# A change to a kernel

A Trainium2 kernel in raw Bass. Each change is traced through the code before it is run; then its result is given, and at the end why.

## The inputs

From the reference program:

~~~python
D_MODEL = 1024
BATCH = 1
SEQ = 128
DEPTH = 1
DEC_BATCH = 1
DEC_SEQ = 512
PAST_LEN = 128
GRID_W = 64
RMS_EPS = 1e-6
DN_HEADS = 8
DN_DK = 128
DN_DV = 128
DN_WK = DN_HEADS * DN_DK
DN_WV = DN_HEADS * DN_DV
DN_CONV = 3
DN_CHUNK = 64
NA_HEADS = 8
NA_HD = 64
NA_W = NA_HEADS * NA_HD
NA_KR = 8
NA_KC = 16
NA_QCB = 16
NA_SLAB = 32
NA_NCB = GRID_W // NA_QCB
FFN_HIDDEN = -(-8 * D_MODEL // (3 * 256)) * 256
OFF_Z = 2 * DN_WK + DN_WV
OFF_BETA = OFF_Z + DN_WV
OFF_A = OFF_BETA + 2 * DN_HEADS
OFF_NA = OFF_A + 2 * DN_HEADS
OFF_GATE = OFF_NA + 3 * NA_W
N_IN = OFF_GATE + 2 * D_MODEL
kernel_name = 'hybrid_deltanet_natten_dit_step'
_drawn_inputs = setup_inputs
def setup_inputs(seed: int = 0) -> dict:
    key = jax.random.key(seed)
    ks = jax.random.split(key, 26)
    f32 = jnp.float32
    D = D_MODEL
    def nrm(k, shape, s):
        return jax.random.normal(k, shape, f32) * s
    dt = jnp.exp(jax.random.uniform(ks[13], (DEPTH, 2, DN_HEADS), f32, math.log(1e-3), math.log(1e-1)))
    return {
        'x_prompt': nrm(ks[0], (BATCH, SEQ, D), 1.0),
        'x_sample': nrm(ks[1], (DEC_BATCH, DEC_SEQ, D), 1.0),
        'c': nrm(ks[2], (DEC_BATCH, D), 1.0),
        'cache_na_k': nrm(ks[3], (DEC_BATCH, DEPTH, PAST_LEN, NA_HEADS, NA_HD), 1.0),
        'cache_na_v': nrm(ks[4], (DEC_BATCH, DEPTH, PAST_LEN, NA_HEADS, NA_HD), 1.0),
        'state_dn': nrm(ks[5], (DEC_BATCH, DEPTH, 2, DN_HEADS, DN_DK, DN_DV), DN_DK ** -0.5),
        'c_ctx': nrm(ks[6], (D,), 1.0),
        'w_ada': nrm(ks[7], (DEPTH, D, 6 * D), 0.5 * D ** -0.5),
        'b_ada': nrm(ks[8], (DEPTH, 6 * D), 0.02),
        'norm1_g': 1.0 + nrm(ks[9], (DEPTH, D), 0.02),
        'w_in': nrm(ks[10], (DEPTH, D, N_IN), D ** -0.5),
        'dn_conv': nrm(ks[11], (DEPTH, DN_CONV, 2 * DN_WK + DN_WV), DN_CONV ** -0.5),
        'dn_a_log': jnp.log(jax.random.uniform(ks[12], (DEPTH, 2, DN_HEADS), f32, 1.0, 16.0)),
        'dn_dt_bias': dt + jnp.log(-jnp.expm1(-dt)),
        'dn_norm_g': 1.0 + nrm(ks[14], (DEPTH, DN_DV), 0.02),
        'w_pa': nrm(ks[15], (DEPTH, DN_WV, D), DN_WV ** -0.5),
        'na_qnorm_g': 1.0 + nrm(ks[16], (DEPTH, NA_HD), 0.02),
        'na_knorm_g': 1.0 + nrm(ks[17], (DEPTH, NA_HD), 0.02),
        'na_rpb': nrm(ks[18], (DEPTH, NA_HEADS, 2 * NA_KR - 1, 2 * NA_KC - 1), 0.1),
        'w_pb': nrm(ks[19], (DEPTH, NA_W, D), NA_W ** -0.5),
        'w_out': nrm(ks[20], (DEPTH, D, D), D ** -0.5),
        'norm2_g': 1.0 + nrm(ks[21], (DEPTH, D), 0.02),
        'ffn_w1': nrm(ks[22], (DEPTH, D, FFN_HIDDEN), D ** -0.5),
        'ffn_w3': nrm(ks[23], (DEPTH, D, FFN_HIDDEN), D ** -0.5),
        'ffn_w2': nrm(ks[24], (DEPTH, FFN_HIDDEN, D), FFN_HIDDEN ** -0.5),
    }
def setup_inputs(seed=0):
    import zlib
    import numpy as np
    out = dict(_drawn_inputs(seed))
    spreads = {}
    factors = {'cache_na_k': 5.32,
     'cache_na_v': 3.913,
     'state_dn': 6.653,
     'dn_norm_g': 26.873,
     'na_qnorm_g': 8.0,
     'na_knorm_g': 8.21,
     'na_rpb': 64.0,
     'norm2_g': 8.0}
    for name, (base, spread) in spreads.items():
        noise = np.random.default_rng([zlib.crc32(name.encode()), seed]).standard_normal(out[name].shape)
        drawn = base * np.exp(spread * noise) if base else spread * noise
        out[name] = jnp.asarray(drawn.astype(out[name].dtype))
    for name, factor in factors.items():
        out[name] = (out[name] * factor).astype(out[name].dtype)
    return out
~~~

## The kernel

This version passes the check below. Parts that the changes do not touch are left out, as marked.

~~~python
from contextlib import ExitStack
import numpy as np
import concourse.bass as bass
from concourse import mybir
F32 = mybir.dt.float32
F32R = mybir.dt.float32r
ACT = mybir.ActivationFunctionType
ALU = mybir.AluOpType
AX = mybir.AxisListType
ds = bass.ds
P = 128
D = 1024
KD = D // P
CTX, LAT = 128, 512
TOK = LAT + CTX
NT = TOK // P
CT = LAT // P
EPS = 1e-6
H, DK = 8, 128
U = 2 * NT
# ... lines 21 to 23 left out
NA_H, NA_D = 8, 64
# ... lines 25 to 29 left out
GRID_W, ROWS = 64, 8
KR, KC = 8, 16
RPB = (2 * KR - 1) * (2 * KC - 1)
NEG = -1e30
NG, EG, NEG_EG, EK, GL, BETA = range(6)
NPRM = 6
LEVELS = (16,)
LE, GE, GT, LT, ID, ONE = range(6)
NSQ = 6
PAIRS = GT
def shape_constants():
# ... lines 41 to 53 left out
    for cb in range(GRID_W // KC):
        q = cb * KC + np.arange(P)[:, None] % KC
        key = (cb - 1) * KC + np.arange(3 * KC)[None]
        first = np.clip(q - KC // 2, 0, GRID_W - KC)
        window[:, cb] = np.where((key >= first) & (key < first + KC), 0.0, NEG)
    return squares.reshape(P, -1), levels.reshape(P, -1), window.reshape(P, -1)
class Steps:
    def __init__(self, sem, names):
        self.sem, self.names, self.at = sem, names, {n: i + 1 for i, n in enumerate(names)}
        assert len(self.at) == len(names), names
        self.n, self.next, self.owed = len(names), 0, 0
    def done(self, ins, name):
        assert self.names[self.next % self.n] == name, (self.names[self.next % self.n], name)
        ins.then_inc(self.sem, 1 + self.owed)
        self.next, self.owed = self.next + 1, 0
    def pass_to(self, name):
        while self.names[self.next % self.n] != name:
            self.next, self.owed = self.next + 1, self.owed + 1
# ... lines 72 to 79 left out
    def value(self, turn, name):
        return (turn + 1) * self.n + self.at[name]
    def after(self, name):
        return self.at[name]
def wait_apart(e, passed, *waits):
    values = [value if isinstance(value, int) else e.to_reg(value) for _, value in waits]
    e.wait_ge(passed, 1)
# ... lines 87 to 93 stand in the diff
    for s in range(NT):
        if s:
            names += [f"ks {s} {d}" for d in "fb"]
        names += [f"y {s} {d}" for d in "fb"]
# ... lines 98 to 104 stand in the diff
            names += [f"qs {s} {d}" for d in "fb"]
        names += [f"v {s} {d}" for d in "fb"]
        names += ["hi 6"] + [f"state {d}" for d in "fb"] if not s else []
    return names + ["silu q", "silu k", "square", "silu z", "silu v", "o square", "o norm", "norm"]
NE, NE_LAST = 3, 7
# ... lines 110 to 114 left out
STRIPS = {"first": (0, "k", 1, "v", "z", 2), "mid": ("q", 0, "k", 1, "v", "z", 2), "last": (0, 1, 2, 3, 4, 5, "z", 6)}
# ... lines 116 to 122 left out
def dve_steps():
# ... lines 124 to 131 stand in the diff
        names += [f"conv {n}" for n in CONV_AT[s][0]]
        names += ["lo 6"] if s == NT - 1 else []
        names += [f"S {s} {d}" for d in "fb"] if 0 < s < NT - 1 else []
# ... lines 135 to 138 left out
UNITS = [(p, hh, c) for p in range(KP) for c in range(NT) for hh in range(2)]
G = len(UNITS)
PAIRS_OF_HEADS = G // 2
def key_tiles(c):
    if c == CT:
        return [], 3 * P, (3 * P, 4 * P)
    first, last = max(c - 1, 0), min(c + 1, CT - 1)
    at = P if last - first == 1 else 0
# ... lines 147 to 249 left out
def act_ff_steps():
    names = ["up 0 0", "A21 1", "up 0 1", "A22 1", "A11 1", "A12 1", "A11 2", "A21 2", "silu 0", "T1", "T2", "A12 2", "A22 2", "T3", "T4"]
    names += ["silu 1", "A11 3", "S1 3", "S2 3", "silu 2", "A12 3", "S3 3", "S4 3", "A22 3"]
    late = ["B11 2", "D1 2"]
    for n in range(FIRST, LAST + 1):
        kind, what = TURNS[n]
        if kind == "up":
# ... lines 257 to 264 left out
            else:
                names += [f"D2 {n}", f"S3 {n + 1}", f"B21 {n}", f"D3 {n}", f"B22 {n}", f"S4 {n + 1}", f"A22 {n + 1}", f"D4 {n}"]
                late = []
# ... lines 268 to 276 left out
def dve_ff_steps():
    names = ["up 0 0", "A21 1", "up 0 1", "A22 1", "A11 1", "A12 1", "t gate", "t up", "A11 2", "A21 2", "sum T1", "sum T3", "sum T2", "sum T4"]
    names += ["hid 0", "A12 2", "A22 2", "T1", "T2", "hid 1", "A11 3", "T3", "S1 3", "S2 3", "hid 2", "A12 3", "S3 3", "T4", "S4 3", "A22 3", "sum D1 2"]
    soon, late = [], ["B11 2", "D1 2"]
    for n in range(FIRST, LAST + 1):
        more = [f"{o} {n + 1}" for o in OPERANDS] if n < LAST else []
        w = dict(zip(OPERANDS, more))
        if TURNS[n][0] == "up":
# ... lines 285 to 288 left out
            if even(n):
                names += [w["S2"], f"hid {n}", f"sum D1 {n}", *AT_HIDDEN.get(n, ()), w["S3"], w["S4"], w["A22"]]
                soon, late = [], [f"B11 {n}", f"D1 {n}"]
            elif TURNS[n + 1][0] == "up":
                names += [f"sum D2 {n}", f"sum D3 {n}", w["S2"], f"hid {n}", f"D2 {n}", f"sum D4 {n}", w["S3"], w["S4"], w["A22"]]
                soon, late = [f"D3 {n}", f"B22 {n}"], [f"B21 {n}", f"D4 {n}"]
            else:
                names += [f"sum D2 {n}", f"sum D3 {n}", f"hid {n}"]
                soon, late = [], []
# ... lines 298 to 305 left out
        for done, o in second if TURNS[n][1][1] == 1 else usual:
# ... lines 307 to 315 left out
def build(nc, A):
    top = ExitStack()
    with top:
        def sb(name, shape, stack=top, dtype=F32):
            return stack.enter_context(nc.sbuf_tensor(name, shape, dtype))
        def sem(name):
            return top.enter_context(nc.semaphore(name))
# ... lines 323 to 326 left out
        sq_c = sb("sq_c", [P, NSQ, P])
        lv_c = sb("lv_c", [P, 2 * len(LEVELS) + 2, 32])
        cols = sb("cols", [P, 160])
# ... lines 330 to 339 left out
        ps = top.enter_context(nc.psum_tensor("ps", [P, 8, 512], F32))
# ... lines 341 to 346 left out
        IDN = sq_c[:, ID, :]
# ... lines 348 to 353 left out
        PAIR = 2 * P
# ... lines 355 to 383 left out
        mods_mm = sem("mods_mm")
# ... lines 385 to 391 stand in the diff
        ba_turned = sem("ba_turned")
        ba_act = sem("ba_act")
        ba_dve = sem("ba_dve")
# ... lines 395 to 401 stand in the diff
        prm_done = sem("prm_done")
# ... lines 403 to 405 left out
        raw = {k: sem(f"raw_{k}") for k in "qkv"}
        ld_e = sem("ld_e")
        strip_e = sem("strip_e")
# ... lines 409 to 414 stand in the diff
        st_S = sem("st_S")
        slot = {"q": 0, "k": 1, "v": 2, "z": 3}
        pe_dn = Steps(sem("pe_dn"), pe_steps())
        act_dn = Steps(sem("act_dn"), act_steps())
        dve_dn = Steps(sem("dve_dn"), dve_steps())
# ... lines 420 to 482 left out
        rpb_rows_dram = nc.dram_tensor("rpb_rows_dram", (KC, NA_H * (2 * KR - 1) * 3 * KC), F32)
# ... lines 484 to 489 left out
        WH = [WAH_r[:, (2 + i) * D:(3 + i) * D].rearrange("p (k c) -> p k c", k=KD) for i in range(2)]
# ... lines 491 to 496 left out
        rows = sb("rows", [P, 2, P], start)
# ... lines 498 to 501 left out
        alog = sb("alog", [P, 2 * H], start)
        dtb = sb("dtb", [P, 2 * H], start)
# ... lines 504 to 509 left out
        diag = rstd[:, :].rearrange("p (t c) -> p t c", t=NT)
# ... lines 511 to 514 left out
        gcr = xinf[0:40, 3840:3840 + TOK]
# ... lines 516 to 518 left out
        dn = work.enter_context(ExitStack())
# ... lines 520 to 528 stand in the diff
        Sc = sb("Sc", [P, 2, P], dn)
        rv = sb("rv", [P, 4, P], dn)
# ... lines 531 to 536 stand in the diff
        Pc, Pc_r = sb_rounded("Pc", [P, U, 32], dn)
        taps = sb("taps", [P, 3, 3], dn)
        nrm = sb("nrm", [P, 2, NT], dn)
# ... lines 540 to 547 left out
        L32, Lown = Pc, Yc[:, :, 0:16]
# ... lines 549 to 558 left out
        conv = sb("conv", [P, 3, TOK + 4], dn)
        msk = sb("msk", [P, 2, P], dn)
        X64 = sb("X64", [P, NT, 64], dn)
        XT = sb("XT", [P, U, P], dn)
# ... lines 563 to 577 left out
        GQ, GK = 140, 141
# ... lines 579 to 622 left out
        late = top.enter_context(ExitStack())
# ... lines 624 to 661 left out
        def blocks_of(flat, at, n=KD // 2):
# ... lines 663 to 720 left out
        def wide(w):
# ... lines 722 to 728 left out
        def typed(t, lo=0, n=NT):
            return t.rearrange("p (d t) c -> p d t c", d=2)[:, :, lo:lo + n, :]
        @block.sync
        def _(e):
            squares_in = A["squares"].rearrange("p (a b) -> p a b", b=P)
            e.dma_start(sq_c[:, ID:ONE + 1, :], squares_in[:, ID:ONE + 1, :]).then_inc(ld_const, 16)
            for t in range(NT):
                src = A["x_sample"][0, t * P:(t + 1) * P, :] if t < CT else A["x_prompt"][0]
# ... lines 737 to 745 left out
            def ada_in(i):
                for j in range(2):
                    for kind in range(2):
                        src = w_ada[:, 4 * j:4 * j + 4, kind * D + i * PAIR:kind * D + (i + 1) * PAIR]
                        e.dma_start(WP[i][:, 4 * j:4 * j + 4, kind * PAIR:(kind + 1) * PAIR], src).then_inc(ld_wp[i][j], 16)
# ... lines 751 to 757 left out
            e.dma_start(wba[:, :, :], w_in[:, :, OFF_BETA:OFF_BETA + 4 * H]).then_inc(ld_wba, 16)
# ... lines 759 to 770 stand in the diff
            def decay_rows(h):
                e.dma_start(GCB[:, :, :], gc_dram.rearrange("(d h) c -> h d c", d=2)[ds(h, 1), :, :].rearrange("o d c -> (o d) c").partition_broadcast(P)).then_inc(ld_gc, 16)
# ... lines 773 to 775 left out
            def extra_in(h, j):
                e.wait_ge(strip_e, h * NE + (j + 1))
                e.dma_start(WE, w_in[:, :, ds(OFF_NA + EXT[h * NE + j] * P, P)]).then_inc(ld_e, 16)
            def extra_store(h, j):
                e.wait_ge(e_out, h * NE + (j + 2))
# ... lines 781 to 793 left out
            def ada_second(h):
                e.wait_ge(pe_dn.sem, pe_dn.value(h, "ada half"))
                e.dma_start(WA, w_ada[:, :, ds((18 + h * 4) * P, 2 * P)]).then_inc(ld_wa[1], 16)
            def rows_out(h):
                e.wait_ge(act_dn.sem, act_dn.value(h, "ada rows"))
                for j in range(4):
                    e.dma_start(heads_rows[32 * j + 2 * h:32 * j + 2 * h + 2, :], arow[32 * j:32 * j + 2, :]).then_inc(rows_kept, 16)
            def states_out(h):
# ... lines 802 to 807 stand in the diff
                else:
                    e.wait_ge(strip["q"], h + 2)
                    e.dma_start(LASTW[0], w_in[:, :, ds(OFF_NA + EXT[(h + 1) * NE] * P, P)]).then_inc(ld_w["q"], 16)
                extra_in(h, 1)
                extra_store(h, 0)
# ... lines 813 to 818 stand in the diff
                if strips_after_next:
# ... lines 820 to 824 left out
                else:
                    e.wait_ge(strip_e, (h + 1) * NE + 1)
                    e.dma_start(LASTW[1], w_in[:, :, ds(OFF_NA + EXT[(h + 1) * NE + 1] * P, P)]).then_inc(ld_e, 16)
# ... lines 828 to 830 left out
                strip_in(kind, 1)
# ... lines 832 to 839 stand in the diff
            e.dma_start(rpb_dram[0:1, 32 + NA_H * RPB:], zrow[:, :]).then_inc(rpb_pad, 16)
            e.dma_start(rpb_dram[0:1, 32:32 + NA_H * RPB], A["na_rpb"][0].rearrange("h a b -> (h a b)").unsqueeze(0)).then_inc(rpb_pad, 16)
            e.wait_ge(cum_mm, 1)
            e.dma_start(sq_c[:, PAIRS, :], A["squares"][:, NSQ * P:(NSQ + 1) * P]).then_inc(ld_pairs, 16)
# ... lines 844 to 849 left out
            for r in range(ROWS):
                src = rpb_rows_dram[:, :].rearrange("c (h x) -> c h x", h=NA_H)[:, :, (KR - 1 - r) * 3 * KC:(KR - 1 - r + ROWS) * 3 * KC]
# ... lines 852 to 855 left out
            last = H - 1
# ... lines 857 to 873 left out
            def bias_in(p, hh):
                e.dma_start(bias[:, hh, :, :].rearrange("p r x -> p (r x)"), rpb_table_dram[:, 2 * p + hh, :]).then_inc(ld_bias[hh], 16)
# ... lines 876 to 878 left out
            extra_store(last, 0)
            last_strip(1)
# ... lines 881 to 886 stand in the diff
                e.dma_start(f0[:, j, :], ext_dram[KP * j:KP * j + 1, :, :].rearrange("o p c -> p (o c)")).then_inc(ld_f0, 16)
            extra_store(last, 2)
# ... lines 889 to 895 left out
            e.wait_ge(pe_dn.sem, pe_dn.value(last, "Y6"))
            e.wait_ge(dve_dn.sem, dve_dn.value(last, "Y6"))
# ... lines 898 to 912 left out
            e.wait_ge(pool_dn.sem, pool_dn.value(last, "A"))
# ... lines 914 to 984 left out
            def wait(steps, name):
                e.wait_ge(steps.sem, steps.after(name))
# ... lines 987 to 1034 left out
        def _(e):
# ... lines 1036 to 1114 left out
            first, second = range(0, KD // 2), range(KD // 2, KD)
# ... lines 1116 to 1168 left out
            for d, t in ((0, CT), (1, CT), *((d, t) for d in range(2) for t in range(CT))):
                dst = ps[:, (5, 7)[d], t * P:(t + 1) * P] if t < CT else ps[:, 6, (2 + d) * P:(3 + d) * P]
# ... lines 1171 to 1174 left out
            for d in range(2):
                for t in range(NT):
                    dst = ps[32 * d:32 * d + H, t // CT, (t % CT) * P:(t % CT + 1) * P]
# ... lines 1178 to 1193 left out
            for k in range(KD):
# ... lines 1195 to 1202 left out
                    pe_dn.done(m, "norm")
# ... lines 1204 to 1210 stand in the diff
                    e.wait_ge(steps.sem, steps.value(turn, name))
                fill = [(kind, k) for kind in STRIPS[part][:-2] for k in range(KD)]
# ... lines 1213 to 1235 left out
                def sums_free(kind):
                    if kind == "z" and more:
                        e.wait_ge(raw["v"], h + 2)
                    elif kind == "z":
                        e.wait_ge(e_out, h * NE + NE_LAST)
                    elif kind == order[0]:
                        if part == "first":
                            e.wait_ge(gc_out, 1)
# ... lines 1244 to 1251 stand in the diff
                def taken_out(of):
                    if isinstance(of, str):
                        e.wait_ge(raw[of], h + 2)
                    else:
                        e.wait_ge(e_out, h * NE + (of + 2))
                def filler(queue, n):
                    for _ in range(min(n, len(queue))):
                        kind, k = queue.pop(0)
                        if k == 0:
                            sums_free(kind)
                        strip_mm(kind, k)
                gaps = ("P4", "turn P4", "Y4", "turn Y4", "P5", "turn P5", "Y5", "turn Y5", "P6", "Y6", "scan", "first")
                before = dict(zip(gaps, {
                    "first": (12, 0, 3, 1, 1, 1, 1, 0, 2, 1, 1, 1),
                    "mid": (12, 2, 2, 2, 2, 2, 2, 1, 3, 2, 1, 1),
# ... lines 1267 to 1286 stand in the diff
                        m = e.matmul(ps[g:g + 32, 5, r:r + P], one[:, u, :], other[:, u, :], start=True, stop=True, skip_group_check=True)
                    pe_dn.done(m, f"{name} wide")
# ... lines 1289 to 1292 left out
                for n in (4, 5):
                    filler(fill, before[f"P{n}"])
                    wait(dve_dn, f"X{n - 1}")
                    wait(act_dn, "L diag" if n < 5 else "L pairs")
                    if n == 4:
# ... lines 1298 to 1304 stand in the diff
                    turn_wide(f"P{n}")
                    filler(fill, before[f"Y{n}"])
                    wait(dve_dn, f"XT{n - 1}")
                    if n < 5:
                        wait(dve_dn, f"P{n}")
                    else:
                        wait(act_dn, "P5")
# ... lines 1312 to 1319 left out
                wait_apart(e, vec_out, (act_dn.sem, act_dn.value(h, "Y5")), (dve_dn.sem, dve_dn.value(h, "Y5")))
                for u in (t + d * NT for t in range(NT) for d in range(2)):
                    lo, hi, d = (0, 64, 0) if u < NT else (64, 0, 1)
# ... lines 1323 to 1326 left out
                wait_apart(e, vec_out, (act_dn.sem, act_dn.value(h, "P6")), (dve_dn.sem, dve_dn.value(h, "P6")))
                for u in (t + d * NT for t in range(NT) for d in range(2)):
                    lo, hi, d = (0, 64, 0) if u < NT else (64, 0, 1)
# ... lines 1330 to 1337 left out
                for s in range(NT):
                    tile = ((CT, CT), (0, 3), (1, 2), (2, 1), (3, 0))[s]
                    if s:
                        for d in range(2):
                            if s > 1:
                                wait(dve_dn, f"S {s - 1} {'fb'[d]}")
                            for w in range(2):
                                m = e.matmul(ps[:, 2 + d, w * P:(w + 1) * P], kq[:, tile[d], w, :], S[:, d, :], start=True, stop=True, skip_group_check=True)
                            pe_dn.done(m, f"ks {s} {'fb'[d]}")
                        filler(zfill, 1)
                    for d in range(2):
# ... lines 1349 to 1355 stand in the diff
                        u = d * NT + tile[d]
                        wait(act_dn, f"v {s} {'fb'[d]}")
                        if s:
                            wait(dve_dn, f"o {s - 1} {'fb'[d]}")
                        if s == 1:
                            wait(act_dn, f"state {'fb'[d]}")
# ... lines 1362 to 1366 left out
                def turn_o():
                    wait(act_dn, "silu z")
                    wait(dve_dn, "o normed")
                    for t in range(NT):
                        dst = ps[:, 0, t * P:(t + 1) * P] if t < CT else ps[:, 1, 0:P]
# ... lines 1372 to 1409 left out
            def wait(steps, name):
                e.wait_ge(steps.sem, steps.after(name))
# ... lines 1412 to 1717 left out
        def _(e):
# ... lines 1719 to 1769 left out
            ada_out_row(3)
# ... lines 1771 to 1777 stand in the diff
            e.wait_ge(ba_mm, 1)
# ... lines 1779 to 1785 left out
            e.activation(sp[:, 2, :, :], sp[:, 1, :, :], ACT.Exp, scale=-1.0).then_inc(ba_act, 1)
# ... lines 1787 to 1789 left out
            def silu(kind, turn):
# ... lines 1791 to 1810 left out
            def decay(turn):
# ... lines 1812 to 1820 left out
            for n in range(6):
                kind, d = (EG, EG, EK, EK, GL, GL)[n], n % 2
                src = ps[:, 4, n * 40:(n + 1) * 40].rearrange("p (t h) -> p t h", h=H)
# ... lines 1824 to 1850 left out
                e.wait_ge(pe_dn.sem, pe_dn.value(h - 1, "kq"))
                e.wait_ge(pool_dn.sem, pool_dn.value(h - 1, "A"))
# ... lines 1853 to 1865 left out
            def head(h, part):
                more = part != "last"
                def wait(steps, name, turn=h):
                    e.wait_ge(steps.sem, steps.value(turn, name))
                def big(at):
# ... lines 1871 to 1875 left out
                    src = raw_of(part, kind) if kind is not None else W[:, slot["q"], :, :]
                    dst = big_of(part, kind, first_of(h)) if kind is not None else WH[first_of(h + 1)]
# ... lines 1878 to 1892 left out
                big("2")
# ... lines 1894 to 1909 stand in the diff
                    wait(pe_dn, f"{name} wide")
# ... lines 1911 to 1922 left out
                wait(pe_dn, "ada half")
                e.wait_ge(rows_kept, h * 4 * 16)
                act_dn.done(e.activation(arow[:, 0:2 * P], ps[:, 4, 0:2 * P], ACT.Copy), "ada half")
                if part != "first":
                    strip_out(1)
                wide_out("Y4", "Y4")
# ... lines 1929 to 1934 stand in the diff
                strip_out(2)
                wide_out("Y5", "Y5 wide")
                wait(pe_dn, "Y5")
                act_dn.done(e.activation(Yc[:, :, :], ps[:, 6, 0:U * 32].rearrange("p (u c) -> p u c", u=U), ACT.Copy), "Y5")
                wait(pe_dn, "ada rows")
                act_dn.done(e.activation(arow[:, 2 * P:4 * P], ps[:, 4, 0:2 * P], ACT.Copy), "ada rows")
                big("5")
                wait(pe_dn, "P6")
# ... lines 1943 to 1998 left out
                if not more:
# ... lines 2000 to 2003 left out
                    of_heads = ps[:, 7, 272:272 + 8 * H].rearrange("p (s h c) -> p h s c", s=4, c=2)
# ... lines 2005 to 2011 stand in the diff
# ... lines 2012 to 2018 left out
# ... lines 2019 to 2025 stand in the diff
                    e.wait_ge(pe_na.sem, pe_na.after("sums c 0"))
                    act_na.done(e.activation(ss0[:, :, LAT:TOK], both_kinds(4), ACT.Ln, bias=epsc[:, 0:1], scale=1.0 / NA_D), "ln 0")
# ... lines 2028 to 2058 left out
            e.wait_ge(pool_dn.sem, pool_dn.value(H - 1, "A"))
            e.wait_ge(st_S, 16 * 2 * H + 32)
            pa_hi_of(1)
            def wait(steps, name):
                e.wait_ge(steps.sem, steps.after(name))
# ... lines 2064 to 2144 left out
            def wait(steps, name):
                e.wait_ge(steps.sem, steps.after(name))
# ... lines 2147 to 2320 left out
        def _(e):
# ... lines 2322 to 2391 left out
            exact_h(7)
# ... lines 2393 to 2399 stand in the diff
            e.memset(raws[:, :, 2 + TOK:4 + TOK], 0.0).then_inc(zero_done, 1)
            def taps_of(h):
                ctap = cols[:, CONV:CONV + 72].rearrange("p (t j h) -> p t j h", t=3, j=3)
                dve_dn.done(e.tensor_copy(taps[:, :, :], ctap[:, :, :, ds(h, 1)].rearrange("p t j o -> p t (j o)")), "taps")
# ... lines 2404 to 2409 left out
                    e.wait_ge(dve_dn.sem, dve_dn.value(turn, "taps"))
# ... lines 2411 to 2419 left out
                dve_dn.done(e.tensor_copy(prm[:, :, :], params[:, ds(h, 1), :, :].rearrange("p o k u -> p (o k) u")), "prm")
# ... lines 2421 to 2432 left out
            taps_of(0)
# ... lines 2434 to 2440 stand in the diff
            e.tensor_tensor(sp[:, 0, :, :], logits[:, :, 2 * H:4 * H], dtb[:, :].unsqueeze(1).to_broadcast([P, NT, 2 * H]), ALU.add).then_inc(ba_dve, 1)
# ... lines 2442 to 2446 left out
            e.tensor_tensor(sp[:, 2, :, :], sp[:, 3, :, :], sp[:, 1, :, :], ALU.add).then_inc(ba_dve, 1)
# ... lines 2448 to 2462 left out
            for u in range(U):
# ... lines 2464 to 2466 left out
                src = ps[:, (5, 7)[d], t * P:(t + 1) * P] if t < CT else ps[:, 6, (2 + d) * P:(3 + d) * P]
# ... lines 2468 to 2474 left out
            e.tensor_scalar(params[:, :, BETA, :], params[:, :, BETA, :], 1.0, None, ALU.add).then_inc(prm_done, 1)
# ... lines 2476 to 2478 left out
            dve_dn.pass_to("prm")
            prm_of(0)
# ... lines 2481 to 2487 stand in the diff
            def head(h, part):
                more = part != "last"
                def wait(steps, name, turn=h):
                    e.wait_ge(steps.sem, steps.value(turn, name))
                def done(m, name):
                    dve_dn.done(m, name)
# ... lines 2494 to 2545 left out
                done(e.tensor_tensor(Xc[:, :, :].rearrange("p u (b c) -> p u b c", b=2), X16.rearrange("p (u c) -> p u c", u=U).unsqueeze(2).to_broadcast([P, U, 2, 16]), own16, ALU.mult), "X3")
                def turn_x(n):
                    wait(dve_dn, f"X{n}")
                    for q in range(4):
# ... lines 2550 to 2555 stand in the diff
                small("3")
                wait(pe_dn, "Y4")
                done(e.tensor_tensor(Xc[:, :, :], Xc[:, :, :], ps[:, 6, 0:U * 32].rearrange("p (u c) -> p u c", u=U), ALU.add), "X4")
# ... lines 2559 to 2561 left out
                e.tensor_copy(X64[32:64, 0:NT, 32:64], Xc[32:64, 0:NT, :])
                e.tensor_copy(X64[64:96, 0:NT, 0:32], Xc[64:96, NT:U, :])
                done(e.tensor_copy(X64[96:128, 0:NT, 32:64], Xc[96:128, NT:U, :]), "X64")
# ... lines 2565 to 2570 stand in the diff
                e.transpose(XT[0:32, 0:NT, 32:64], Yc[32:64, 0:NT, :])
                e.transpose(XT[64:96, 0:NT, 96:128], Yc[96:128, 0:NT, :])
                e.transpose(XT[32:64, NT:U, 0:32], Yc[0:32, NT:U, :])
                done(e.transpose(XT[96:128, NT:U, 64:96], Yc[64:96, NT:U, :]), "XT64")
                small("5")
                wait(pe_dn, "P6")
                done(e.tensor_copy(P6c[0:64, 0:NT, :], ps[0:64, 6, 0:NT * 64].rearrange("p (u c) -> p u c", u=NT)), "P6")
                small("z")
                wait(pe_dn, "Y6")
                done(e.tensor_copy(XT[64:128, NT:U, 0:64], ps[64:128, 3, 0:NT * 64].rearrange("p (u c) -> p u c", u=NT)), "Y6")
                if more:
                    taps_of(h + 1)
# ... lines 2583 to 2589 stand in the diff
                            conv_piece(name, h)
                        else:
                            dve_dn.leave_out(f"conv {name}")
                if not more:
                    dve_dn.leave_out("taps")
                for s in range(NT):
                    tile = ((CT, CT), (0, 3), (1, 2), (2, 1), (3, 0))[s]
                    if s:
# ... lines 2598 to 2605 stand in the diff
                    for d in range(2):
                        u = d * NT + tile[d]
                        if 0 < s < NT - 1:
                            wait(pe_dn, f"av {s} {'fb'[d]}")
                            if s > 1:
                                wait(dve_dn, f"S {s - 1} {'fb'[d]}")
                            else:
                                e.wait_ge(ld_S, 32 * (h + 1))
                            done(e.scalar_tensor_tensor(S[:, d, :], S[:, d, :], prm[:, GL, u:u + 1], ps[:, (5, 7)[d], P:2 * P], ALU.mult, ALU.add), f"S {s} {'fb'[d]}")
# ... lines 2615 to 2657 left out
            def wait(steps, name):
                e.wait_ge(steps.sem, steps.after(name))
# ... lines 2660 to 2701 left out
            def minimum(g):
                p, hh, c = UNITS[g]
# ... lines 2704 to 2709 left out
                add = bm[:, hh, c if c < CT else 0, lo:hi]
# ... lines 2711 to 2801 left out
            def wait(steps, name):
                e.wait_ge(steps.sem, steps.after(name))
# ... lines 2804 to 3099 left out
                def wait(steps, name, turn=h):
                    e.wait_ge(steps.sem, steps.value(turn, name))
# ... lines 3102 to 3105 left out
                pool_dn.done(e.tensor_tensor(typed(AT[:, :, :]), kqs[:, :, 1, :].unsqueeze(1).to_broadcast([P, 2, NT, P]), typed(dtm[:, :, :]), ALU.mult), "A")
# ... lines 3107 to 3115 left out
            e.wait_ge(pe_dn.sem, pe_dn.value(H - 1, "Y6"))
            e.wait_ge(dve_dn.sem, dve_dn.value(H - 1, "Y6"))
# ... lines 3118 to 3137 left out
            def wait(steps, name):
                e.wait_ge(steps.sem, steps.after(name))
# ... lines 3140 to 3165 left out
def kernel(**inputs):
# ... lines 3167 to 3171 left out
    A = {n: nc.dram_tensor("in_" + n, a.shape, mybir.dt.from_np(a.dtype), kind="ExternalInput").ap() for n, a in arrays.items()}
    for name, shape in _OUTS:
        A[name] = nc.dram_tensor("out_" + name, shape, F32, kind="ExternalOutput").ap()
# ... lines 3175 to 3177 left out
~~~

## The check

Each version is built for the chip and then run in the instruction-level simulator with its race detector on. The run must end, and the outputs must be finite and agree with the reference within bounds. A version can fail by a data race, a semaphore race, a deadlock, NaN or inf, wrong values, a read of memory that it has not written, or a refusal by the build. The simulator fills memory that was never written with NaN and refuses most reads of bytes that still belong to an earlier tile.

## Change 1, to the kernel above

~~~diff
--- before.py
+++ after.py
@@ -87,7 +87,7 @@
     for (sem, _), value in zip(waits, values):
         e.wait_ge(sem, value)
 def pe_steps():
-    names = ["turn k v"]
+    names = []
     for n in (4, 5):
         names += [f"P{n} wide"] + (["ada half"] if n == 4 else []) + [f"P{n}", f"Y{n} wide"] + (["ada rows"] if n == 5 else []) + [f"Y{n}"]
     names += ["P6", "Y6"]
@@ -98,7 +98,7 @@
         names += [f"av {s} {d}" for d in "fb"]
     return names + ["norm", "kq", "turn o"]
 def act_steps():
-    names = ["kq", "L32", "L diag", "hi 1", "hi 2", "L pairs", "kd", "v rows", "hi 2 late", "P4", "hi 3", "ada half", "Y4", "hi 4", "P5 wide", "P5", "Y5 wide", "Y5", "ada rows", "hi 5", "P6", "hi z", "decay", "Y6"]
+    names = ["kq", "L32", "L diag", "hi 1", "hi 2", "L pairs", "hi 2 late", "P4", "hi 3", "ada half", "Y4", "hi 4", "kd", "P5 wide", "P5", "Y5 wide", "Y5", "ada rows", "hi 5", "P6", "hi z", "decay", "Y6"]
     for s in range(NT):
         names += ["hi 7"] if s == NT - 1 else []
         if s:
@@ -124,8 +124,8 @@
     names = ["L", "L32", "X one", "L32 turned", "L own", "L16", "L16 turned"] + [f"row {t}" for t in range(15)] + ["lo 1"]
     for t in range(15):
         names += [f"term {t}", f"lane {t}"] + {6: ["lo 2"], 9: ["lo 2 late"]}.get(t, [])
-    names += ["X3", "XT3", "P4", "lo 3", "X4", "XT4", "lo 4"]
-    names += ["X64", "XT diag", "Y5", "XT64", "lo 5", "P6", "lo z", "Y6", "taps"]
+    names += ["X3", "XT3", "k turned", "v turned", "P4", "lo 3", "X4", "XT4", "lo 4"]
+    names += ["X64", "XT diag", "v rows", "Y5", "XT64", "lo 5", "P6", "lo z", "Y6", "taps"]
     for s in range(NT):
         if s:
             names += [f"r {s} {d}" for d in "fb"]
@@ -385,7 +385,7 @@
         mods_out = sem("mods_out")
         ada_out = sem("ada_out")
         gain_done = sem("gain_done")
-        ld_ba = sem("ld_ba")
+        ld_mid = sem("ld_mid")
         ld_wba = sem("ld_wba")
         ba_mm = sem("ba_mm")
         ba_T = sem("ba_T")
@@ -395,7 +395,7 @@
         cum_mm = sem("cum_mm")
         gc_mm = sem("gc_mm")
         gc_out = sem("gc_out")
-        st_gc = sem("st_gc")
+        st_mid = sem("st_mid")
         ld_gc = sem("ld_gc")
         dt_sub = sem("dt_sub")
         dt_first = sem("dt_first")
@@ -409,6 +409,7 @@
         e_out = sem("e_out")
         st_e = sem("st_e")
         gc_dram = nc.dram_tensor("gc_dram", (2 * H, TOK), F32)
+        kv_dram = [nc.dram_tensor(f"{w}_dram", (4, P // 4, 4, TOK // 4), F32) for w in "kv"]
         x_dram = nc.dram_tensor("x_dram", (P, KD, TOK), F32)
         ext_dram = nc.dram_tensor("ext_dram", (NE * (H - 1) + NE_LAST, P, TOK), F32)
         ld_S = sem("ld_S")
@@ -520,9 +521,11 @@
         kq = sb("kq", [P, NT, 2, P], dn)
         zs = sb("zs", [P, TOK], dn)
         sqkq = sb("sqkq", [P, NT, 2, P], dn)
-        sb("under_vrow", [P, 2 * 136 * U - 120 * U], dn)
+        kT = sb("kT", [P, TOK], dn)
+        sb("under_vrow", [P, 2 * 136 * U - 120 * U - TOK], dn)
         all_rows = sb("all_rows", [P, 120 * U], dn)[:, :]
-        vrow = sb("vrow", [P, NT, P], dn)
+        vrow = sb("vrow", [P, TOK], dn)
+        by_quarter = [t.rearrange("p (q t c) -> p q t c", q=4, t=NT) for t in (kT[:, :], vrow[:, :])]
         kd = sb("kd", [P, U, P], dn)
         gm = sb("gm", [P, U, P], dn)
         dt = sb("dt", [P, U, P], dn)
@@ -531,6 +534,7 @@
         rr, vn = rv[:, 0:2, :], rv[:, 2:4, :]
         tq = sb("tq", [P, 2, P], dn)
         ob = sb("ob", [P, 2, NT, P], dn)
+        turned = [ob[:, w, :, :].rearrange("p t c -> p (t c)") for w in range(2)]
         prm = sb("prm", [P, NPRM, U], dn)
         GCB = sb("GCB", [P, 2, TOK], dn)
         Xc = sb("Xc", [P, U, 32], dn)
@@ -759,12 +763,12 @@
             ada_in(2)
             ada_in(3)
             opening_in("v")
-            e.dma_start(sq_c[:, 0:ID, :], squares_in[:, 0:ID, :]).then_inc(ld_ba, 16)
-            e.dma_start(alog[:, :], A["dn_a_log"].rearrange("o d h -> o (d h)").partition_broadcast(P)).then_inc(ld_ba, 16)
-            e.dma_start(dtb[:, :], A["dn_dt_bias"].rearrange("o d h -> o (d h)").partition_broadcast(P)).then_inc(ld_ba, 16)
+            e.dma_start(sq_c[:, 0:ID, :], squares_in[:, 0:ID, :]).then_inc(ld_mid, 16)
+            e.dma_start(alog[:, :], A["dn_a_log"].rearrange("o d h -> o (d h)").partition_broadcast(P)).then_inc(ld_mid, 16)
+            e.dma_start(dtb[:, :], A["dn_dt_bias"].rearrange("o d h -> o (d h)").partition_broadcast(P)).then_inc(ld_mid, 16)
             for j, name in enumerate(("na_qnorm_g", "na_knorm_g")):
                 for hh in range(2):
-                    e.dma_start(cols[NA_D * hh:NA_D * (hh + 1), GQ + j:GQ + j + 1], A[name].rearrange("o d -> d o")).then_inc(ld_ba, 16)
+                    e.dma_start(cols[NA_D * hh:NA_D * (hh + 1), GQ + j:GQ + j + 1], A[name].rearrange("o d -> d o")).then_inc(ld_mid, 16)
             e.dma_start(WE, w_in[:, :, OFF_NA:OFF_NA + P]).then_inc(ld_e, 16)
             e.wait_ge(x_out, 2 * NT)
             e.dma_start(x_dram[:, :, :], xs[:, :, :]).then_inc(st_x, 16)
@@ -802,6 +806,14 @@
                 for d in range(2):
                     e.wait_ge(act_dn.sem, act_dn.value(h, f"state {'fb'[d]}"))
                     e.dma_start(A["new_state"][0, 0, d, ds(h, 1), :, :].rearrange("o k v -> k (o v)"), Sc[:, d, :]).then_inc(st_S, 16)
+            def turns(h):
+                for w in range(2):
+                    e.wait_ge(dve_dn.sem, dve_dn.value(h, f"{'kv'[w]} turned"))
+                    for a in range(4):
+                        e.dma_start(kv_dram[w][a, :, :, :].rearrange("j q x -> q j x"), turned[w][:, a * (TOK // 4):(a + 1) * (TOK // 4)]).then_inc(st_mid, 16)
+                for w in range(2):
+                    e.wait_ge(st_mid, 32 + 128 * h + 64 * (w + 1))
+                    e.dma_start((kT, vrow)[w][:, :], kv_dram[w][:, :, :, :].rearrange("a j q x -> (a j) (q x)")).then_inc(ld_mid, 16)
             def head(h, strips_after_next):
                 if strips_after_next:
                     strip_in("q", h + 2)
@@ -813,6 +825,7 @@
                 ada_second(h)
                 if strips_after_next:
                     strip_in("k", h + 2)
+                turns(h)
                 extra_in(h, 2)
                 extra_store(h, 1)
                 rows_out(h)
@@ -832,8 +845,8 @@
             e.wait_ge(ada_sel, 4)
             e.wait_ge(gc_out, 1)
             for d in range(2):
-                e.dma_start(gc_dram[d * H:(d + 1) * H, :], gcr[32 * d:32 * d + H, :]).then_inc(st_gc, 16)
-            e.wait_ge(st_gc, 32)
+                e.dma_start(gc_dram[d * H:(d + 1) * H, :], gcr[32 * d:32 * d + H, :]).then_inc(st_mid, 16)
+            e.wait_ge(st_mid, 32)
             opening(0, True)
             e.wait_ge(zrow_done, 1)
             e.dma_start(rpb_dram[0:1, 0:32], zrow[:, :]).then_inc(rpb_pad, 16)
@@ -881,6 +894,7 @@
             last_in(4, ld_e)
             extra_store(last, 1)
             ada_second(last)
+            turns(last)
             last_strip(2)
             e.wait_ge(st_e, 16 * (max(EXT.index(KP * j) for j in range(3)) + 1) + 16)
             for j in range(3):
@@ -1204,7 +1218,7 @@
                 if k == 4:
                     e.wait_ge(act_dn.sem, act_dn.value(-1, "norm"))
                     products(0)
-                    pe_dn.pass_to("turn k v")
+                    pe_dn.pass_to("P4 wide")
             def head(h, part):
                 more = part != "last"
                 def wait(steps, name, turn=h):
@@ -1244,8 +1258,10 @@
                     elif kind == order[1]:
                         wait(act_dn, "kq")
                     elif kind == order[2]:
-                        wait(act_dn, "kd")
-                        wait(act_dn, "v rows")
+                        if part == "first":
+                            e.wait_ge(raw["q"], 2)
+                        else:
+                            e.wait_ge(e_out, h * NE + 1)
                     else:
                         i = order.index(kind)
                         taken_out(order[0] if i == 3 else order[i - 1])
@@ -1267,20 +1283,7 @@
                     "last": (12, 2, 2, 2, 2, 2, 2, 2, 3, 3, 4, 4)}[part]))
                 assert KD + sum(before.values()) == len(fill)
                 wait(dve_dn, "o out", h - 1)
-                filler(fill, 2)
-                if part == "first":
-                    e.wait_ge(raw["q"], 2)
-                else:
-                    e.wait_ge(e_out, h * NE + 1)
-                wait(act_dn, "silu v", h - 1)
-                for w in range(2):
-                    for t in range(NT):
-                        at = 1 + t * P + (t == CT)
-                        src = kq[:, t, 0, :] if w == 0 else conv[:, 2, at:at + P]
-                        dst = ps[:, 2 + w, t * P:(t + 1) * P] if t < CT else ps[:, 4, w * P:(w + 1) * P]
-                        m = e.transpose(dst, src, IDN)
-                pe_dn.done(m, "turn k v")
-                filler(fill, KD - 2)
+                filler(fill, KD)
                 def wide(name, one, other):
                     for u in range(U):
                         g, r = 32 * (u % 4), u // 4 * P
@@ -1298,7 +1301,6 @@
                         taken_out(order[1])
                     wide(f"P{n}", Xc, LNTd if n < 5 else LNTp)
                     if n == 4:
-                        wait(act_dn, "kd")
                         pe_dn.done(ada_rows(4, 2 * P, WA, ld_wa[0:1], h * 16 + 16), "ada half")
                     filler(fill, before[f"turn P{n}"])
                     wait(act_dn, f"P{n}" if n < 5 else "P5 wide")
@@ -1349,7 +1351,10 @@
                         u = d * NT + tile[d]
                         if s:
                             wait(dve_dn, f"r {s} {'fb'[d]}")
-                        m = e.matmul(ps[:, (4, 6)[d], 0:P], XT[:, u, :], rr[:, d, :] if s else vrow[:, CT, :], start=True, stop=True)
+                        if s:
+                            m = e.matmul(ps[:, (4, 6)[d], 0:P], XT[:, u, :], rr[:, d, :], start=True, stop=True)
+                        else:
+                            m = e.matmul(ps[:, (4, 6)[d], 0:P].rearrange("p (q c) -> p q c", q=4), XT[:, u, :], by_quarter[1][:, :, CT, :], start=True, stop=True)
                         pe_dn.done(m, f"y {s} {'fb'[d]}")
                     filler(zfill if s else fill, 1 if s else before["first"])
                     for d in range(2):
@@ -1771,7 +1776,7 @@
             opening_big(OPENING_BIG["v"], W[:, slot["v"], :, :], ld_w["v"], 16)
             round_h(6)
             round_h(7)
-            e.wait_ge(ld_ba, 16 * 7)
+            e.wait_ge(ld_mid, 16 * 7)
             e.activation(alog[:, :], alog[:, :], ACT.Exp).then_inc(ba_act, 1)
             e.wait_ge(zero_done, 3)
             raw_out("q", 1)
@@ -1894,16 +1899,6 @@
                 for p, c, u in ((0, 32, 0), (64, 96, 0), (32, 0, NT), (96, 64, NT)):
                     m = e.activation(LNTp[p:p + 32, u:u + NT, c:c + 32], LNT[p:p + 32, u:u + NT, c:c + 32], ACT.Copy)
                 act_dn.done(m, "L pairs")
-                wait(pe_dn, "turn k v")
-                for u in range(U):
-                    t = u % NT
-                    src = ps[:, 2, t * P:(t + 1) * P] if t < CT else ps[:, 4, 0:P]
-                    m = e.activation(kd[:, u, :], src, ACT.Copy, scale=prm[:, EK, u:u + 1])
-                act_dn.done(m, "kd")
-                for t in range(NT):
-                    src = ps[:, 3, t * P:(t + 1) * P] if t < CT else ps[:, 4, P:2 * P]
-                    m = e.activation(vrow[:, t, :], src, ACT.Copy, scale=nrm[:, 0, t:t + 1])
-                act_dn.done(m, "v rows")
                 if more:
                     e.preload_act_table_set("exp_and_others")
                 def wide_out(name, done):
@@ -1929,6 +1924,10 @@
                 if part == "first":
                     strip_out(1)
                 big("4")
+                e.wait_ge(ld_mid, 16 * 7 + 32 * h + 16)
+                for u in range(U):
+                    m = e.activation(kd[:, u, :].rearrange("p (q c) -> p q c", q=4), by_quarter[0][:, :, u % NT, :], ACT.Copy, scale=prm[:, EK, u:u + 1])
+                act_dn.done(m, "kd")
                 wide_out("P5", "P5 wide")
                 wait(pe_dn, "P5")
                 act_dn.done(e.activation(Pc[:, :, :], ps[:, 6, 0:U * 32].rearrange("p (u c) -> p u c", u=U), ACT.Copy), "P5")
@@ -2005,7 +2004,6 @@
                     e.activation(mods[:, 16:48, :].rearrange("p (h s) c -> p h s c", s=4), of_heads, ACT.Copy).then_inc(mods_out, 1)
                     act_dn.pass_to("o square")
                 if more:
-                    wait(pe_dn, "turn k v")
                     silu("v", h)
                 wait(dve_dn, "o scaled")
                 for t in range(NT):
@@ -2019,7 +2017,7 @@
                 else:
                     act_dn.pass_to("kq")
                     e.preload_act_table_set("natural_log_exp_and_others")
-                    wait(pe_dn, "turn k v")
+                    wait(dve_dn, "v turned")
                     e.wait_ge(pe_na.sem, pe_na.after("sums k 0"))
                     act_na.done(e.activation(ss0[:, 1, 0:LAT], ps[:, 6, :], ACT.Ln, bias=epsc[:, 0:1], scale=1.0 / NA_D), "ln k 0")
                     e.activation(ss0[:, 0, 0:LAT], ps[:, 5, :], ACT.Ln, bias=epsc[:, 0:1], scale=1.0 / NA_D)
@@ -2393,7 +2391,7 @@
             small_h(6)
             small_h(7)
             opening_kind("v", 4)
-            e.wait_ge(ld_ba, 16 * 7)
+            e.wait_ge(ld_mid, 16 * 7)
             e.tensor_scalar(msk[:, :, :], sq_c[:, LE:GE + 1, :], 1.0, -NEG, ALU.subtract, ALU.mult).then_inc(zero_done, 1)
             e.memset(raws[:, :, 0:1], 0.0)
             e.memset(raws[:, :, 1 + LAT:2 + LAT], 0.0)
@@ -2434,7 +2432,7 @@
             for name in ("q0", "q1", "q"):
                 dve_dn.pass_to(f"conv {name}")
                 conv_piece(name, -1)
-            e.wait_ge(ld_ba, 16 * 7)
+            e.wait_ge(ld_mid, 16 * 7)
             e.tensor_scalar(cols[:, GQ:GQ + 1], cols[:, GQ:GQ + 1], float(NA_D) ** -0.5, None, ALU.mult).then_inc(gain_q, 1)
             e.wait_ge(ba_turned, 1)
             logits = ps[:, 6, 64:64 + NT * 32].rearrange("p (t c) -> p t c", t=NT)
@@ -2481,7 +2479,7 @@
             dve_dn.pass_to("1/norm")
             row_scales(-1)
             e.wait_ge(zrow_done, 2)
-            e.wait_ge(st_gc, 32)
+            e.wait_ge(st_mid, 32)
             dve_dn.pass_to("L")
             dve_dn.settle(e)
             opening_small(WE_r, WE, WH[0], 6)
@@ -2550,6 +2548,11 @@
                         m = e.transpose(XTd[q * 32:q * 32 + 32, :, q * 32:q * 32 + 32], Xc[q * 32:q * 32 + 32, :, :])
                     done(m, f"XT{n}")
                 turn_x(3)
+                wait(act_dn, "silu v", h - 1)
+                to_k, to_v = (t.rearrange("p (a t c) -> p t a c", a=4, t=NT) for t in turned)
+                done(e.transpose(to_k, kq[:, :, 0, :].rearrange("p t (a c) -> p t a c", a=4)), "k turned")
+                e.transpose(to_v[:, 0:CT, :, :], conv[:, 2, 1:1 + LAT].rearrange("p (t a c) -> p t a c", t=CT, a=4))
+                done(e.transpose(to_v[:, CT, :, :], conv[:, 2, 2 + LAT:2 + TOK].rearrange("p (a c) -> p a c", a=4)), "v turned")
                 wait(pe_dn, "P4")
                 mask = lv_c[:, 0:2, :].unsqueeze(2).to_broadcast([P, 2, NT, 32])
                 done(e.tensor_tensor(typed(Pc[:, :, :]), ps[:, 6, 0:U * 32].rearrange("p (d t c) -> p d t c", d=2, t=NT), mask, ALU.mult), "P4")
@@ -2565,6 +2568,9 @@
                 for q in range(4):
                     m = e.transpose(XT[q * 32:q * 32 + 32, :, q * 32:q * 32 + 32], Xc[q * 32:q * 32 + 32, :, :])
                 done(m, "XT diag")
+                e.wait_ge(ld_mid, 16 * 7 + 32 * h + 32)
+                vb = nrm[:, 0, :].unsqueeze(1).unsqueeze(3).to_broadcast([P, 4, NT, P // 4])
+                done(e.tensor_tensor(by_quarter[1], by_quarter[1], vb, ALU.mult), "v rows")
                 wait(act_dn, "Y5")
                 e.tensor_copy(X64[32:64, 0:NT, 0:32], Yc[32:64, 0:NT, :])
                 done(e.tensor_copy(X64[64:96, 0:NT, 32:64], Yc[64:96, NT:U, :]), "Y5")
@@ -2583,7 +2589,7 @@
                 def conv_next(s, after):
                     for name in CONV_AT[s][after]:
                         if more and name == "v0":
-                            wait(pe_dn, "turn k v")
+                            wait(dve_dn, "v turned")
                         elif more and name[1:] == "0":
                             wait(act_dn, f"silu {name[0]}", h - 1)
                         if more:
@@ -2598,8 +2604,9 @@
                         for d in range(2):
                             u = d * NT + tile[d]
                             wait(pe_dn, f"ks {s} {'fb'[d]}")
-                            wait(act_dn, "v rows")
-                            done(e.scalar_tensor_tensor(rr[:, d, :], ps[:, 2 + d, 0:P], prm[:, NEG_EG, u:u + 1], vrow[:, tile[d], :], ALU.mult, ALU.add), f"r {s} {'fb'[d]}")
+                            wait(dve_dn, "v rows")
+                            r, below = (t.rearrange("p (q c) -> p q c", q=4) for t in (rr[:, d, :], ps[:, 2 + d, 0:P]))
+                            done(e.scalar_tensor_tensor(r, below, prm[:, NEG_EG, u:u + 1], by_quarter[1][:, :, tile[d], :], ALU.mult, ALU.add), f"r {s} {'fb'[d]}")
                     conv_next(s, 0)
                     if s == NT - 1:
                         small("6")
~~~

### Trace

1. The diff, in order.
- `pe_steps`, `act_steps`, `dve_steps`: "turn k v" goes; "kd" moves after "hi 4"; "k turned", "v turned", "v rows" become DVE steps.
- `ld_ba` is renamed `ld_mid`, `st_gc` is renamed `st_mid`.
- `kv_dram`: two DRAM tensors (4, 32, 4, 160).
- `kT` [128, 640] is carved from `under_vrow`; `vrow` becomes flat; `by_quarter` views both as q, t, c; `turned` aliases `ob`.
- Seven opening loads count on `ld_mid`.
- `turns(h)`: 8 stores on `st_mid`, 2 loads on `ld_mid`, called in `head` and for `last`; the `gc_dram` stores use `st_mid`.
- PE: `pass_to("P4 wide")`; new waits for `order[2]`; the PE transposes go; the wait on "kd" before "ada half" goes; the s=0 matmul reads `by_quarter[1]`.
- ACT: "kd" reads `kT` after `ld_mid`; "v rows" goes; two waits on "turn k v" are removed or replaced.
- DVE: transposes into `turned`; in-place scaling of `vrow`; new waits; "r" reads `by_quarter[1]`.

2. Space. `under_vrow` was 2·136·10 − 1200 = 1520 floats. It becomes 880, plus 640 for `kT`. The total and the offset of `vrow` stay as they were. The padding hints at an overlay, but its lines are left out.

3. Store layout. TOK//4 = 160. `turned[w]` has free order (a, t, c). VectorE transposes 32×32 blocks, per the Trainium skill, "VectorE: DVE Perf Modes". So `turned[0][32q+j, a, t, c]` = `kq[32q+c, t, 0, 32a+j]`: feature 32q+c, token 32a+j of tile t. The source is [128, 160] with partition 32q+j. The destination `"j q x -> q j x"` walks q, then j, then x, which matches partition order. Its access pattern is [4, 32, 160] against the source's [128, 160], 20480 elements each, in runs of 640 bytes.

4. Load layout. `"a j q x -> (a j) (q x)"` gives partition 32a+j, which is the token, and free order (q, t, c). `by_quarter[0][:, :, t, :]` yields features q·32+c in order, as `kd[:, u, :]` split by q=4 expects. For v, `conv[:, 2, 1:1 + LAT]` and `2 + LAT:2 + TOK` match the old `at` = 1 + t·128, and 514 for t=4. `vb` broadcasts `nrm[:, 0, t]` over q and c, the old scale. The values agree with the old code.

5. Semaphore `st_mid`, head 0. It stands at 32 after `e.wait_ge(st_mid, 32)`. The first loop of `turns` issues four k stores after "k turned", then four v stores after "v turned". No wait on `st_mid` lies between the two groups, so all eight are issued before the second loop begins. That loop waits `32 + 128 * h + 64 * (w + 1)`: 96 for w=0 and 160 for w=1. Head 3 waits 480 and 544. Head 7 waits 992 and 1056.

6. Does 96 mean the four k stores have landed? Eight DMAs worth 128 in all are in flight on one semaphore, and the wait asks for 64 of them. The Trainium skill, "DMA: Bandwidth & Descriptors", states that completion is not FIFO per issuing engine, and that with two DMAs on one semaphore a later one's increments can fill the count for an earlier one. Three k stores and one v store reach 96 just as well.

7. The same skill page makes it sharper. The engine count is the largest k ≤ 16 dividing both slowest dims. With 4 and 128, as written, that is 4, and the sequencer adds the other 12 at once. Eight stores would then post 96 at issue, giving 128 ≥ 96 before any byte lands. Whatever the lowering, the wait at 96 can be met by different sets of increments. The load into `kT` behind it may read `kv_dram[0]` while it is still being written. The wait at 160 needs all eight and is sound.

8. Semaphore `ld_mid`. The seven opening loads give 112, and all three waits ask for the full 112. In `turns(0)` the `kT` load is issued, then SP waits for `st_mid` ≥ 160, then issues the `vrow` load. That wait concerns stores only and does not order the `kT` load's completion. ACT waits `16 * 7 + 32 * h + 16`: 128 for h=0, 224 for h=3, 352 for h=7. The `vrow` load alone can bring 112 to 128, so ACT may read `kT` early. This is a second ambiguous wait. DVE's 144, 240 and 368 need both loads and are sound.

9. `turned` over `ob`. DVE overwrites `ob` in head h. DVE must follow the previous head's readers of `ob`. `"o out"` of head h−1 comes earlier on DVE's own queue, whatever PE's wait for it; the lines for `ob`'s readers are left out. In the other direction, "v rows" waits 144, the `vrow` load follows all eight stores, and the "o" steps come later on DVE. The stores have therefore read `ob` before it is rewritten.

10. `kT` and `vrow` reuse across heads. The load in head h follows "k turned" of head h on DVE. That follows every "r" of head h−1 in DVE's program order. PE's "y 0" read and ACT's "kd" read of head h−1 precede "av", for which DVE waits in head h−1 at `wait(pe_dn, f"av {s} ...")`, provided PE's "av" waits cover "kd". PE's "av" waits are printed; the "av" matmuls behind them are left out.

11. PE's "y 0" reads `vrow`. It formerly had `wait(act_dn, "v rows")` through `sums_free`. Now the diff shows no PE wait on DVE "v rows". That step precedes "P6" in `dve_steps`, and PE waits on `dve_dn.value(h, "P6")` before the scan. The order then rests on a later DVE instruction's increment, an indirect cover.

12. Removed waits. ACT's `silu("v", h)` loses "turn k v". It writes `conv[:, 2]`, which DVE "v turned" reads. DVE's "conv v0" waits for "v turned"; the waits inside `silu` are left out. Banks 2 to 4 no longer hold transposes, so dropping "kd" before "ada half" frees nothing still read. The `raw["q"]` and `e_out` waits move to `order[2]`.

13. Deadlock. SP now blocks on DVE "k turned" before `extra_in(h, 2)`. DVE reaches it after "XT3" and ACT's "silu v" of h−1. `extra_in(h, 1)` and `ada_second(h)` are issued earlier. ACT's "kd" follows "hi 4" and needs only `turns`. No cycle shows in the printed lines.

14. Legality. The new matmul output is 128 contiguous fp32 in one bank. The moving operand has steps of 160 inside a partition. The transposes use 128 partitions and multiples of 32, with four-dimensional views that the passing code did not print; a refusal is possible but nothing printed demands it.

15. Weighing. The wait `st_mid` ≥ 96 in `turns(0)` comes first and is ambiguous on every schedule, since all eight stores are issued before it. The race on `kv_dram[0]` is its consequence and lies behind it. The ambiguous `ld_mid` ≥ 128 comes later. A build refusal and the indirect cover of step 11 are only possible. The forecast is a semaphore race on `st_mid` in head 0.

Verdict before the run: it fails with a semaphore race (chance of passing: 6 in 100).

### Result

The version failed with a semaphore race.

~~~text
SemaphoreRace: SP (I-149) waits for semaphore $153 st_mid >= 96, which can be met by SP (I-139) (incremented it to 48), SP (I-140) (incremented it to 64), SP (I-141) (incremented it to 80), SP (I-142) (incremented it to 96) and also by SP (I-144) (incremented it to 112), SP (I-145) (incremented it to 128), SP (I-146) (incremented it to 144), SP (I-147) (incremented it to 160): on hardware the wait may pass after either.
~~~

## Trying a fix

Steps 5 to 7 found it: in `turns(0)`, SP (I-149) waits for 96, meant for k stores I-139 to I-142, while v stores I-144 to I-147 are already issued. Step 8's `ld_mid` wait on ACT has the same slip; both need full counts.

~~~diff
--- before.py
+++ after.py
@@ -812,6 +812,6 @@
                     for a in range(4):
                         e.dma_start(kv_dram[w][a, :, :, :].rearrange("j q x -> q j x"), turned[w][:, a * (TOK // 4):(a + 1) * (TOK // 4)]).then_inc(st_mid, 16)
+                e.wait_ge(st_mid, 32 + 128 * (h + 1))
                 for w in range(2):
-                    e.wait_ge(st_mid, 32 + 128 * h + 64 * (w + 1))
                     e.dma_start((kT, vrow)[w][:, :], kv_dram[w][:, :, :, :].rearrange("a j q x -> (a j) (q x)")).then_inc(ld_mid, 16)
             def head(h, strips_after_next):
@@ -1925,5 +1925,5 @@
                     strip_out(1)
                 big("4")
-                e.wait_ge(ld_mid, 16 * 7 + 32 * h + 16)
+                e.wait_ge(ld_mid, 16 * 7 + 32 * h + 32)
                 for u in range(U):
                     m = e.activation(kd[:, u, :].rearrange("p (q c) -> p q c", q=4), by_quarter[0][:, :, u % NT, :], ACT.Copy, scale=prm[:, EK, u:u + 1])
~~~

In head 0, SP waits for 160 and ACT for 144, each counting every increment issued so far. The next head's loads follow DVE's full wait through "k turned". ACT now also needs "v turned", which DVE reaches before its wait on "P4", so no cycle appears. Space is unchanged. The main risk is a hidden overlap of `kT` or `ob` in left-out lines; it weighs less than the closed faults. Chance of passing: 83 in 100.

The patched version passed the check.

The run confirms the pair of waits for the check (not run on a chip); no run tested the `ld_mid` hunk alone. The patch cures both faults, giving up the `kT` load's overlap with the v stores and "kd"'s with the `vrow` load. "Both need full counts" is too strong: separate semaphores would serve. "ACT now also needs "v turned"" is false: the first loop waited for it before either load.

## Why change 1 failed

The deciding rule is in the Trainium skill, "DMA: Bandwidth & Descriptors": DMAs in flight on one semaphore fill each other's count, so where the uncounted increments are ordered neither after the wait nor after the increments that it counts, as here, only the full total proves landing. On a chip the `kT` load could read `kv_dram[0]` stale (not run). Before the change k and v were turned on PE, without DMAs, and `e.wait_ge(st_gc, 32)` covered both of its stores.

The trace in hindsight. Steps 5 and 6 decided it. Step 1 miscounts: "two waits on "turn k v" are removed or replaced" on ACT; there are three, one inside the removed "kd" block, one before `silu("v", h)`, one replaced by "v turned". Step 7's four engines and 96 posted at issue rest on a guessed lowering that no run shows. Steps 2, 9, 10 and 12 rested on left-out lines. The patched version keeps the layouts, the transposes and the cover of "y 0", so the doubts of steps 9 to 14 are settled for the check, not for the chip. No run shows step 8's fault alone.

To carry over. When a change puts several groups of DMAs on one semaphore, take at each wait the count already reached and add every increment that is ordered neither after the wait nor after the increments that it counts. A wait below that total does not show that the first group has landed.
